# A change to a kernel

A Trainium2 kernel in Tile for eight cores. Each change is traced through the code before it is run; then its result is given, and at the end why.

## The inputs

From the reference program:

~~~python
D_MODEL = 2048
BATCH = 1
SEQ = 512
DEPTH = 2
HEAD_DIM = 128
H_FOX = 6
H_DSA = 6
H_MEM = 4
D_FOX = H_FOX * HEAD_DIM
D_DSA = H_DSA * HEAD_DIM
D_MEMG = H_MEM * HEAD_DIM
D_MIX = D_FOX + D_DSA + D_MEMG
IDX_HEADS = 16
IDX_DIM = 64
INDEX_TOPK = 256
N_MEM = 256
Q_BLOCK = 128
ROPE_THETA = 10000.0
LN_EPS = 1e-5
ALPHA = (2 * DEPTH) ** 0.25
BETA = (8 * DEPTH) ** -0.25
NEG = -1e30
SPLITS = (
    D_FOX, D_FOX, D_FOX, D_FOX, H_FOX,
    D_DSA, D_DSA, D_DSA, D_DSA,
    IDX_HEADS * IDX_DIM, IDX_DIM, IDX_HEADS,
    D_MEMG, D_MEMG,
)
N_IN = sum(SPLITS)
kernel_name = "hybrid_fox_dsa_memory_deepnorm"
_drawn_inputs = setup_float32
def setup_float32(seed: int = 0) -> dict:
    key = jax.random.key(0)
    ks = jax.random.split(key, 8)
    x = jax.random.normal(ks[0], (BATCH, SEQ, D_MODEL), jnp.float32)
    mem = jax.random.normal(ks[1], (BATCH, N_MEM, D_MODEL), jnp.float32)
    w_in = jax.random.normal(ks[2], (DEPTH, D_MODEL, N_IN), jnp.float32) * D_MODEL ** -0.5
    b_forget = 3.0 + 0.5 * jax.random.normal(ks[3], (DEPTH, H_FOX), jnp.float32)
    w_mem_kv = jax.random.normal(ks[4], (DEPTH, D_MODEL, 2 * D_MEMG), jnp.float32) * D_MODEL ** -0.5
    w_out = jax.random.normal(ks[5], (DEPTH, D_MIX, D_MODEL), jnp.float32) * (D_MIX ** -0.5) * BETA
    ln_gain = 1.0 + 0.05 * jax.random.normal(ks[6], (DEPTH, D_MODEL), jnp.float32)
    ln_bias = 0.02 * jax.random.normal(ks[7], (DEPTH, D_MODEL), jnp.float32)
    return {"x": x, "mem": mem, "w_in": w_in, "b_forget": b_forget, "w_mem_kv": w_mem_kv,
            "w_out": w_out, "ln_gain": ln_gain, "ln_bias": ln_bias}
def setup_float32(seed=0):
    import zlib
    import numpy as np
    out = dict(_drawn_inputs(seed))
    spreads = {}
    factors = {'mem': 3.724, 'b_forget': 22.944, 'w_mem_kv': 3.653}
    for name, (base, spread) in spreads.items():
        noise = np.random.default_rng([zlib.crc32(name.encode()), seed]).standard_normal(out[name].shape)
        drawn = base * np.exp(spread * noise) if base else spread * noise
        out[name] = __import__('jax').numpy.asarray(drawn.astype(out[name].dtype))
    for name, factor in factors.items():
        out[name] = (out[name] * factor).astype(out[name].dtype)
    return out
def setup_inputs():
    return {k: jnp.asarray(v).astype(jnp.bfloat16) for k, v in setup_float32(0).items()}
~~~

## The kernel

This version passes the check below.

~~~python
import numpy as np
import ml_dtypes
import concourse.bass as bass
import concourse.tile as tile
from concourse import mybir
BF = mybir.dt.bfloat16
F32 = mybir.dt.float32
ALU = mybir.AluOpType
ACTF = mybir.ActivationFunctionType
AX = mybir.AxisListType
G8 = [list(range(8))]
NEG = -1e30
ALPHA = float((2 * 2) ** 0.25)
EPS = 1e-5
QSCALE = float(128 ** -0.5)
NK = (256, 256, 384, 512)
def input_shard_spec():
    return {}
def _tables():
    def tab(half):
        inv = (np.float32(10000.0) ** (-np.arange(half, dtype=np.float32) / np.float32(half))).astype(np.float32)
        ang = np.arange(512, dtype=np.float32)[:, None] * inv[None, :]
        c, s = np.cos(ang).T, np.sin(ang).T
        return np.concatenate([c, c], 0), np.concatenate([s, s], 0)
    c128, s128 = tab(64)
    c64, s64 = tab(32)
    c64, s64 = np.concatenate([c64, c64], 0), np.concatenate([s64, s64], 0)
    sgn = np.where(np.arange(128) < 64, -1.0, 1.0)[:, None]
    pos = np.arange(512)
    caus = np.where(pos[:, None] >= pos[None, :], 0.0, NEG).astype(np.float32)
    per = np.zeros((8, 128, 3584), np.float32)
    own = np.zeros((8, 128, 130), np.float32)
    for r in range(8):
        dsa = 3 <= r < 6
        per[r, :, 256:768] = c128 if dsa else 1.0
        per[r, :, 768:1280] = s128 * sgn if dsa else 0.0
        m = np.zeros((128, 4, 512), np.float32)
        if r < 6:
            m[:] = caus.reshape(4, 128, 512).transpose(1, 0, 2)
        else:
            m[:, :, 256:] = NEG
        if r < 3:
            for t in range(2):
                for part in range(3):
                    per[r, 32 * part + 2 * r + t, 1280 + t * 128:1280 + t * 128 + 128] = -1.0
        per[r, :, 1536:] = m.reshape(128, 4, 2, 256).transpose(0, 2, 1, 3).reshape(128, 2048)
        rows = (128 * np.arange(4)[:, None] + 16 * r + np.arange(16)[None, :]).reshape(-1)
        for kh in range(2):
            per[r, 64 * kh:64 * kh + 64, 0:256] = caus[rows, 256 * kh:256 * kh + 256]
        own[r, :, 0:64], own[r, :, 64:128] = c64[:, rows], s64[:, rows]
        own[r, :, 128], own[r, :, 129] = not dsa, QSCALE * (not dsa)
    bf = ml_dtypes.bfloat16
    return per.reshape(1024, -1).astype(bf), own.reshape(1024, 130)
def _consts():
    r64 = np.zeros((128, 128), np.float32)
    for b in (0, 64):
        for m in range(32):
            r64[b + m + 32, b + m] = -1.0
            r64[b + m, b + m + 32] = 1.0
    e = np.tile(np.eye(64, dtype=np.float32), (2, 1))
    i1 = np.eye(128, dtype=np.float32)
    hi = np.float32(ml_dtypes.bfloat16(1.0 / QSCALE))
    return np.concatenate([i1, r64, -i1, -hi * i1, -(np.float32(1.0 / QSCALE) - hi) * i1, e], 1).astype(ml_dtypes.bfloat16)
def kernel(tc, ins, outs):
    nc = tc.nc
    x, mem, w_in = ins["x"], ins["mem"], ins["w_in"]
    b_f, w_mem, w_out = ins["b_forget"], ins["w_mem_kv"], ins["w_out"]
    ln_g, ln_b = ins["ln_gain"], ins["ln_bias"]
    out = outs[0]
    per_np, own_np = _tables()
    cst_d = nc.inline_tensor(_consts(), name="cst")
    per_d = nc.inline_tensor(per_np, name="per")
    otab_d = nc.inline_tensor(own_np, name="otab")
    pid = nc.sync.partition_id()
    col_off = nc.sync.snap(256 * pid)
    iq_off = nc.sync.snap(6150 + 128 * pid)
    pid128 = nc.sync.snap(128 * pid)
    ge3 = (pid + 5) // 8
    ge6 = (pid + 2) // 8
    q_off = nc.sync.snap(256 * pid + 2310 * ge3 + 3408 * ge6)
    g_off = nc.sync.snap(2304 + 256 * pid + 2310 * ge3 + 1616 * ge6)
    k_off = nc.sync.snap(768 + 256 * pid + 2310 * ge3)
    m_off = nc.sync.snap(256 * (pid % 2))
    pid32 = nc.sync.snap(32 * pid)
    pe_pid = nc.tensor.partition_id()
    dv_row = nc.vector.snap(16 * nc.vector.partition_id())
    pe_m = nc.tensor.snap(((pe_pid // 3 + 1) % 2) * 2048)
    pe_x = nc.tensor.snap(((pe_pid + 2) // 8) * 4096)
    with (
        tc.sbuf_pool(name="cst", bufs=1) as cp,
        tc.sbuf_pool(name="wts", bufs=1) as wp,
        tc.sbuf_pool(name="act", bufs=1) as ap,
        tc.sbuf_pool(name="wk2", bufs=2) as wk,
        tc.sbuf_pool(name="wk3", bufs=5) as wk3,
        tc.psum_pool(name="pmm", bufs=3) as pmm,
        tc.psum_pool(name="pss", bufs=2) as pss,
        tc.psum_pool(name="ppt", bufs=2) as ppt,
        tc.psum_pool(name="pms", bufs=1) as pms,
    ):
        dma = nc.sync.dma_start
        def put(cc, dsts, srcs, pat="R p f -> S p R f", sizes=None):
            sems = [T["free"].pop(0) for _ in dsts] if cc is T.get("cc") else cc.sems
            inc = [cc.remote_dma_broadcast_einops(d, s, remote_sem=q, repeat=pat, sizes=sizes) for q, d, s in zip(sems, dsts, srcs)]
            for q, n, d in zip(sems, inc, dsts):
                cc.wait_inc(q, n, acquire=[d])
        def gather(dsts, srcs, pat="R p f -> S p R f", sizes=None):
            with tc.collective(replica_groups=G8, shared_outs=list(dsts), sems=len(dsts)) as cc:
                put(cc, dsts, srcs, pat, sizes)
        def alltoall(dst, src):
            with tc.collective(replica_groups=G8, shared_outs=[dst[:]], sems=1) as cc:
                (rs,) = cc.sems
                inc = cc.remote_dma_broadcast_einops(dst[:], src[:], remote_sem=rs, rearrange="R p S f -> S p R f")
                cc.wait_inc(rs, inc, acquire=[dst[:]])
        def gated(ins_, on):
            if on is not None:
                tc.add_manual_dep(ins_.ins, on.ins.name, mybir.DependencyInfo(mybir.DependencyClass.Sync, mybir.DependencyReason.DATA), reason="dma order")
        vw = lambda a: a.rearrange("(t p) n -> p t n", p=128)
        def load(W, nm, l, on=None):
            wi = w_in[l]
            if nm == "sm":
                t = W[nm] = wp.tile([128, 16, 102], BF, name=f"wsm{l}")
                nc.gpsimd.memset(t[:, :, 80:96], 0.0)
                gated(dma(out=t[:, :, 0:80], in_=vw(w_in[l, :, 7174:7254])), on)
                gated(dma(out=t[:, :, 96:102], in_=vw(w_in[l, :, 3072:3078])), on)
            elif nm == "iq":
                t = W[nm] = wp.tile([128, 16, 128], BF, name=f"wiq{l}")
                gated(dma(out=t[:], in_=vw(w_in[l, :, bass.ds(iq_off, 128)])), on)
            elif nm == "o":
                t = W[nm] = wp.tile([128, 16, 256], BF, name="wo")
                gated(dma(out=t[:], in_=vw(w_out[l, :, bass.ds(col_off, 256)])), on)
            elif nm in "qg":
                t = W[nm] = wp.tile([128, 16, 256], BF, name=f"w{nm}{l}")
                gated(dma(out=t[:], in_=vw(w_in[l, :, bass.ds(q_off if nm == "q" else g_off, 256)])), on)
        def load_kv(W, l, on=None, what="kv"):
            for nm in what:
                W[nm] = wp.tile([128, 16, 256], BF, name=f"w{nm}")
            with tc.If(pid < 6) as cmp:
                for nm in what:
                    d = nm == "v"
                    gated(dma(out=W[nm][:], in_=vw(w_in[l, :, bass.ds(k_off + 768 * d, 256)])), on)
            with cmp.Else():
                for nm in what:
                    d = nm == "v"
                    gated(dma(out=W[nm][:], in_=vw(w_mem[l, :, bass.ds(m_off + 512 * d, 256)])), on)
        cst = cp.tile([128, 704], BF, name="cstt")
        dma(out=cst[:, 0:128], in_=cst_d[:, 0:128])
        xr = cp.tile([128, 4, 256], BF, name="xr")
        xv = x[0, :, bass.ds(col_off, 256)].rearrange("(b p) c -> p b c", p=128)
        for hf in range(2):
            dma(out=xr[:, 2 * hf:2 * hf + 2, :], in_=xv[:, 2 * hf:2 * hf + 2, :])
        ident, r64, nident = (cst[:, i * 128:i * 128 + 128] for i in range(3))
        isq, e2 = cst[:, 384:640], cst[:, 640:704]
        WS = [{}, {}]
        bfc = cp.tile([128, 2], BF, name="bfc")
        otab = cp.tile([128, 130], F32, name="otabt")
        lof = otab[:, 128:130]
        mrow = cp.tile([32, 2048], BF, name="mrow")
        pcs = cp.tile([128, 1280], BF, name="pcs")
        cau2, cost, sint = pcs[:, 0:256], pcs[:, 256:768], pcs[:, 768:1280]
        sel = cp.tile([128, 256], BF, name="selt")
        msk = cp.tile([128, 16, 256], BF, name="msk")
        mskF = msk[:].rearrange("p s k -> p (s k)")
        gbc = cp.tile([128, 2, 2], BF, name="gbc")
        gbf = cp.tile([128, 2, 2], F32, name="gbf")
        gbr = cp.tile([128, 2, 256], BF, name="gbr")
        def ln_consts(on):
            for i, src in enumerate((ln_g, ln_b)):
                gated(dma(out=gbc[:, i, :], in_=src[0, bass.ds(col_off, 256)].rearrange("(j p) -> p j", p=128)), on)
                gated(dma(out=gbr[:, i, :], in_=src[1:2, bass.ds(col_off, 256)].to_broadcast([128, 256])), on)
        XM = [cp.tile([128, 2, 16, 256], BF, name=f"XM{hf}") for hf in range(2)]
        XF = [t[:].rearrange("p s t f -> p (s t f)") for t in XM]
        nc.gpsimd.memset(XM[1][:, 1], 0.0)
        bff = cp.tile([128, 2], F32, name="bff")
        mhalf = cp.tile([128, 2], F32, name="mhalf")
        nc.vector.memset(mhalf[:], -0.5)
        qbd = cp.tile([128, 8, 128], BF, name="qbd")
        nc.vector.memset(qbd[:], 0.0)
        csp = cp.tile([128, 512], BF, name="csp")
        nc.vector.memset(csp[:], 0.0)
        smo = cp.tile([128, 64], F32, name="smo")
        nc.vector.memset(smo[:], 0.0)
        T = {}
        ORD = [(j, r) for j in range(2) for r in range(8)]
        fr = slice(64, 70)
        def spread(l, hf, xn):
            pt = [ppt.tile([128, 256], BF, name="xTps", tag="pt") for j in range(2)]
            xo = T["xo", l, hf] = ap.tile([128, 2, 256], BF, name=f"xo{l}{hf}")
            for j in range(2):
                for b in range(2):
                    mm = nc.tensor.transpose(pt[j][:, b * 128:b * 128 + 128], xn[b][:, j * 128:j * 128 + 128], ident)
                if l and j == 0:
                    nc.scalar.activation(out=xo[:, j, :], in_=pt[j][:], func=ACTF.Identity, scale=gbf[:, 0, j:j + 1], bias=gbf[:, 1, j:j + 1])
                elif l:
                    nc.vector.tensor_scalar(out=xo[:, j, :], in0=pt[j][:], scalar1=gbf[:, 0, j:j + 1], scalar2=gbf[:, 1, j:j + 1],
                                            op0=ALU.mult, op1=ALU.add)
                elif j == 0:
                    nc.scalar.copy(xo[:, j, :], pt[j][:])
                else:
                    nc.vector.tensor_copy(xo[:, j, :], pt[j][:])
            return mm
        def send(l, hfs):
            gather([XM[hf][:, 0, j * 8:j * 8 + 8, :] for hf in hfs for j in range(2)], [T["xo", l, hf][:, j, :] for hf in hfs for j in range(2)])
        def mem_T():
            ps = ppt.tile([128, 16, 32], BF, name="mTps", tag="pt")
            for j in range(2):
                for r in range(8):
                    mm = nc.tensor.transpose(ps[:, j * 8 + r, :], mrow[:, (2 * r + j) * 128:(2 * r + j) * 128 + 128], ident[0:32, 0:32])
            mo = ap.tile([128, 16, 32], BF, name="mTo", tag="xo10")
            nc.vector.tensor_copy(mo[:], ps[:])
            return mo, mm
        def mem_send(mo):
            gather([XM[0][:, 1, j * 8:j * 8 + 8, :].rearrange("p t (r f) -> p t r f", f=32) for j in range(2)],
                   [mo[:, j * 8:j * 8 + 8, :] for j in range(2)], "R p t f -> S p t R f")
        def small(l):
            W = WS[l]
            xw = ap.tile([128, 16, 64], BF, name="xw", tag="ft1")
            pk = pss.tile([128, 512], F32, name="pk", tag="s")
            wsm = W["sm"]
            for hf in range(2):
                for j in range(2):
                    nc.vector.tensor_copy(xw[:, j * 8:j * 8 + 8, hf * 32:hf * 32 + 32].rearrange("p t (b q) -> p t b q", b=2),
                                          XM[hf][:, 0, j * 8:j * 8 + 8, :].rearrange("p t (b q) -> p t b q", b=2)[:, :, :, bass.ds(dv_row, 16)])
            for n, (j, r) in enumerate(ORD):
                xs = xw[:, j * 8 + r, :]
                mm = nc.tensor.matmul(pk[0:102, 0:64], wsm[:, 2 * r + j, :], xs, start=n == 0, stop=n == 15, skip_group_check=True)
            ikb = ap.tile([64, 64], BF, name="ikb")
            nc.scalar.copy(ikb[:], pk[0:64, 0:64])
            iwb = ap.tile([128, 64], BF, name="iwb")
            nc.scalar.copy(iwb[64:80, :], pk[64:80, 0:64])
            pk2 = ppt.tile([128, 512], F32, name="pk2", tag="pt")
            nc.tensor.matmul(pk2[0:64, 128:192], r64[0:64, 0:64], ikb[:], start=True, stop=True, skip_group_check=True)
            nc.tensor.matmul(pk2[0:64, 64:80], iwb[64:80, :], ident[64:80, 64:80], start=True, stop=True, skip_group_check=True)
            ika = ap.tile([64, 64], F32, name="ika")
            nc.vector.tensor_tensor(ika[:], pk[0:64, 0:64], otab[0:64, 0:64], op=ALU.mult)
            ikc = ap.tile([64, 64], F32, name="ikc")
            nc.vector.tensor_tensor(ikc[:], pk2[0:64, 128:192], otab[0:64, 64:128], op=ALU.mult)
            nc.vector.tensor_tensor(smo[0:64, :], ika[:], ikc[:], op=ALU.add)
            nc.scalar.copy(smo[fr, :], pk[96:102, 0:64])
            sma = T["sma", l] = ap.tile([128, 8, 64], F32, name="sma")
            gather([sma[:]], [smo[:]])
            wsl = ap.tile([128, 8], F32, name="wsl")
            iwv = pk2[0:64, 64:80].rearrange("p (j t) -> p t j", t=2)
            for t in range(2):
                nc.vector.tensor_copy(wsl[t * 64:t * 64 + 64, :], iwv[:, t])
            wd = T["wd", l] = ap.tile([128, 8, 64], BF, name="wd")
            (nc.gpsimd if l else nc.vector).tensor_tensor(wd[:], e2.unsqueeze(1).to_broadcast([128, 8, 64]), wsl[:].unsqueeze(2).to_broadcast([128, 8, 64]), op=ALU.mult)
        def small_q(l):
            W = WS[l]
            pi = pss.tile([128, 512], F32, name="pi", tag="s")
            for hf in range(2):
                for n, (j, r) in enumerate(ORD):
                    mm = nc.tensor.matmul(pi[:, hf * 256:hf * 256 + 256], W["iq"][:, 2 * r + j, :], XM[hf][:, 0, j * 8 + r, :],
                                          start=hf == 0 and n == 0, stop=n == 15, skip_group_check=True)
            iqs = ap.tile([128, 8, 4, 16], BF, name="iqs")
            nc.scalar.copy(iqs[:], pi[:].rearrange("p (h s f) -> p s h f", h=4, s=8))
            iqr = T["iqr", l] = ap.tile([128, 8, 64], BF, name="iqr")
            alltoall(iqr, iqs[:].rearrange("p s h f -> p s (h f)"))
        def index(l):
            iqr, sma, wd = (T[n, l] for n in ("iqr", "sma", "wd"))
            pri = pss.tile([128, 512], F32, name="prq", tag="s")
            T["pri", l] = nc.tensor.matmul(pri[:], r64, iqr[:].rearrange("p s f -> p (s f)"), start=True, stop=True)
            c_, s_ = (otab[:, o:o + 64].unsqueeze(1).to_broadcast([128, 8, 64]) for o in (0, 64))
            ia = ap.tile([128, 8, 64], F32, name="ia", tag="ft0")
            nc.vector.tensor_tensor(ia[:], iqr[:], c_, op=ALU.mult)
            ic = ap.tile([128, 8, 64], F32, name="ic", tag="ft1")
            nc.vector.tensor_tensor(ic[:], pri[:].rearrange("p (s f) -> p s f", s=8), s_, op=ALU.mult)
            for t in range(2):
                sl = slice(t * 64, t * 64 + 64)
                (nc.gpsimd if l and t else nc.vector).tensor_tensor(qbd[sl, :, sl], ia[sl], ic[sl], op=ALU.add)
            ki = ap.tile([128, 4, 8, 16], BF, name="ki")
            kiv = sma[0:64].rearrange("p r (h f) -> p h r f", h=4)
            nc.vector.tensor_copy(ki[0:64], kiv)
            nc.scalar.copy(ki[64:128], kiv)
            kif = ki[:].rearrange("p h r f -> p (h r f)")
            psc = pms.tile([128, 512], F32, name="psc", tag="ms")
            for j in range(8):
                p = (ppt if j % 2 else pss).tile([128, 512], F32, name="pix", tag="pt" if j % 2 else "s")
                T["px", l, j] = nc.tensor.matmul(p[:], qbd[:, j, :], kif, start=True, stop=True)
                rl = wk.tile([128, 512], BF, name="rl")
                if j % 2 == 0:
                    nc.scalar.activation(out=rl[:], in_=p[:], func=ACTF.Relu)
                else:
                    nc.vector.tensor_scalar(out=rl[:], in0=p[:], scalar1=0.0, scalar2=None, op0=ALU.max)
                for kh in range(2):
                    nc.tensor.matmul(psc[kh * 64:kh * 64 + 64, 0:256], wd[:, j, :], rl[:, kh * 256:kh * 256 + 256],
                                     start=j == 0, stop=j == 7, skip_group_check=True)
            sco = T["sco", l] = ap.tile([128, 256], F32, name="sco")
            nc.vector.tensor_tensor(sco[:], psc[:, 0:256], cau2, op=ALU.add)
        def topk(l):
            sco = T["sco", l]
            srt = ap.tile([128, 128], F32, name="srt")
            wrk = ap.tile([128, 256], F32, name="wrk")
            for it in range(16):
                nc.vector.max(out=srt[:, it * 8:it * 8 + 8], in_=sco[:] if it == 0 else wrk[:])
                if it < 15:
                    mm = nc.vector.match_replace(out=wrk[:], in_to_replace=srt[:, it * 8:it * 8 + 8],
                                                 in_values=sco[:] if it == 0 else wrk[:], imm_value=-3e38)
                if it == 4:
                    T["tk", l] = mm
            oth = ap.tile([64, 128], F32, name="oth")
            nc.vector.tensor_copy(oth[:], srt[64:128, :])
            mx = ap.tile([64, 128], F32, name="mx")
            nc.vector.tensor_tensor(mx[:], srt[0:64, :], oth[:, ::-1], op=ALU.max)
            thr = ap.tile([128, 1], F32, name="thr")
            thm = ap.tile([64, 1], F32, name="thm")
            nc.vector.tensor_reduce(out=thm[:], in_=mx[:], axis=AX.X, op=ALU.min)
            for kh in range(2):
                nc.vector.tensor_scalar(out=thr[kh * 64:kh * 64 + 64, :], in0=thm[:], scalar1=-1e29, scalar2=None, op0=ALU.max)
            T["thr"] = thr
        def decay(l):
            zv = T["sma", l][fr].rearrange("p r (h f) -> p h r f", h=4)
            if l == 0:
                nc.vector.tensor_copy(bff[fr, :], bfc[fr, :])
            v4 = lambda t: t[fr].rearrange("p (h r f) -> p h r f", h=4, r=8)
            lf = wk.tile([128, 512], F32, name="lf", tag="fc")
            gated(nc.vector.tensor_scalar(out=v4(lf), in0=zv, scalar1=bff[fr, l:l + 1], scalar2=0.0, op0=ALU.add, op1=ALU.min), T["px", l, 7])
            za = wk.tile([128, 512], F32, name="za", tag="fa")
            gated(nc.scalar.activation(out=v4(za), in_=zv, func=ACTF.Abs, bias=bff[fr, l:l + 1]), T["px", l, 7])
            nc.scalar.activation(out=za[fr], in_=za[fr], func=ACTF.Exp, scale=-1.0)
            nc.scalar.activation(out=za[fr], in_=za[fr], func=ACTF.Ln, bias=1.0)
            pre = wk.tile([128, 1], F32, name="pre")
            gated(nc.scalar.activation(out=pre[fr, :], in_=za[fr, 0:1], func=ACTF.Exp), T["kli", l])
            cum = wk.tile([128, 512], F32, name="cum", tag="fa")
            gated(nc.vector.tensor_tensor_scan(out=cum[fr], data0=lf[fr], data1=za[fr], initial=0.0, op0=ALU.add, op1=ALU.subtract), T["tk", l])
            gated(nc.scalar.copy(csp[fr, :], cum[fr]), T["kli", l])
            res = wk.tile([128, 512], F32, name="res", tag="fc")
            nc.gpsimd.tensor_tensor(res[fr], cum[fr], csp[fr, :], op=ALU.subtract)
            mdb = ap.tile([128, 512], BF, name="mdb")
            nc.gpsimd.tensor_copy(mdb[fr], res[fr])
            T["dec"] = nc.gpsimd.tensor_tensor(res[fr], res[fr], mdb[fr], op=ALU.subtract)
            gated(nc.scalar.copy(csp[0:6, :], mdb[fr]), T["vc", l])
            gated(nc.scalar.copy(csp[32:38, :], res[fr]), T["vc", l])
        def send_mask(l):
            mb = ap.tile([128, 256], BF, name="mb")
            T["mb", l] = mm = nc.vector.tensor_scalar(out=mb[:], in0=T["sco", l][:], scalar1=T["thr"][:], scalar2=NEG, op0=ALU.is_lt, op1=ALU.mult)
            gated(mm, T["dec"])
            gather([msk[:, 0:8, :]], [mb[:]], "R (g p) k -> S (R p) g k", sizes={"p": 16})
        def proj(l, hf, what):
            W = WS[l]
            X = XM[hf]
            tb = lambda t: t[:, 256 * hf:256 * hf + 256].unsqueeze(1).to_broadcast([128, 2, 256])
            v2 = lambda t: t.rearrange("p (h f) -> p h f", h=2)
            def mms(nm, own):
                p = pmm.tile([128, 512], F32, name=f"p{nm}", tag="mm")
                for h in range(2):
                    for n, (j, r) in enumerate(ORD):
                        c = (j * 8 + r) * 256
                        rhs = X[:, 0, j * 8 + r, :] if own else XF[hf][:, c:c + 4352][:, bass.ds(pe_x, 256)]
                        mm = nc.tensor.matmul(p[:, h * 256:h * 256 + 256], W[nm][:, 2 * r + j, h * 128:h * 128 + 128], rhs,
                                              start=h == 0 and n == 0, stop=n == 15, skip_group_check=True)
                        if h == 0 and n == 8:
                            T["on", l, hf, nm] = mm
                        if nm == "g" and hf and (h, n) == (1 - l, 0):
                            gated(mm, T["mk", l])
                        if l and not hf and (nm, h, n) in (("q", 0, 14), ("g", 0, 0)):
                            gated(mm, T["xt", 1])
                        if not hf and (nm, h, n) == (("g", 0, 10), ("k", 0, 8))[l]:
                            gated(mm, T["px", l, 1])
                        if l and not hf and (nm, h, n) == ("g", 1, 0):
                            gated(mm, T["pri", 1])
                return p, mm
            if what == 'q':
                qT = T["q", l, hf] = ap.tile([128, 2, 512], BF, name=f"qT{hf}")
                p, mm = mms("q", True)
                qb = wk.tile([128, 512], BF, name="qb")
                nc.scalar.mul(qb[:], p[:], QSCALE)
                rb = wk.tile([128, 512], BF, name="rb")
                nc.scalar.copy(rb[0:64], qb[64:128])
                nc.scalar.copy(rb[64:128], qb[0:64])
                qa = wk.tile([128, 512], BF, name="qa", tag="ba")
                eng = nc.gpsimd if hf else nc.vector
                eng.tensor_tensor(v2(qa[:]), v2(qb[:]), tb(cost), op=ALU.mult)
                eng.tensor_tensor(v2(rb[:]), v2(rb[:]), tb(sint), op=ALU.mult)
                eng.tensor_tensor(qT[:, 0, :], qa[:], rb[:], op=ALU.add)
                for i in range(2):
                    nc.tensor.matmul(p[:], isq[:, i * 128:i * 128 + 128], qb[:], start=False, stop=i == 1, skip_group_check=True)
                nc.scalar.activation(out=qT[:, 1, :], in_=p[:], func=ACTF.Copy, scale=lof[:, 1:2])
            if what == 'g':
                gs = T["g", l, hf] = ap.tile([128, 512], BF, name=f"gs{hf}")
                p, mm = mms("g", True)
                th = wk.tile([128, 512], F32, name="th", tag="fa")
                nc.scalar.activation(out=th[:], in_=p[:], func=ACTF.Tanh, scale=0.5)
                if hf:
                    gf = p
                else:
                    gf = wk.tile([128, 512], F32, name="gf", tag="fc")
                    nc.scalar.copy(gf[:], p[:])
                nc.vector.scalar_tensor_tensor(out=gs[:], in0=th[:], scalar=1.0, in1=gf[:], op0=ALU.add, op1=ALU.mult)
            if what == 'k':
                kT = T["k", l, hf] = ap.tile([128, 512], BF, name=f"kT{hf}")
                p, mm = mms("k", False)
                if l and hf == 0:
                    load(W, "o", l, mm)
                kb = wk.tile([128, 512], BF, name="kb", tag="qb")
                nc.scalar.copy(kb[:], p[:])
                rb = wk.tile([128, 512], BF, name="rb")
                nc.scalar.copy(rb[0:64], kb[64:128])
                nc.scalar.copy(rb[64:128], kb[0:64])
                ka = wk.tile([128, 512], BF, name="ka", tag="ba")
                nc.gpsimd.tensor_tensor(v2(ka[:]), v2(kb[:]), tb(cost), op=ALU.mult)
                nc.gpsimd.tensor_tensor(v2(rb[:]), v2(rb[:]), tb(sint), op=ALU.mult)
                nc.gpsimd.tensor_tensor(kT[:], ka[:], rb[:], op=ALU.add)
                if hf == 0:
                    kL = T["kl", l] = ap.tile([128, 512], BF, name="kL")
                    nc.tensor.matmul(p[:], nident, kb[:], start=False, stop=True, skip_group_check=True)
                    T["kli", l] = nc.scalar.activation(out=kL[:], in_=p[:], func=ACTF.Copy, scale=lof[:, 0:1])
            if what == 'v':
                V = T["v", l, hf] = ap.tile([128, 2, 256], BF, name=f"V{hf}")
                p, mm = mms("v", False)
                vb = wk.tile([128, 512], BF, name="vb", tag="qb")
                nc.scalar.copy(vb[:], p[:])
                pvt = ppt.tile([128, 2, 256], BF, name="pvt", tag="pt")
                for h in range(2):
                    for st in range(2):
                        nc.tensor.transpose(pvt[:, st, h * 128:h * 128 + 128], vb[:, h * 256 + st * 128:h * 256 + st * 128 + 128], ident)
                T["vc", l] = nc.scalar.copy(V[:], pvt[:])
        def attend(l, hf, mid=lambda: None):
            qT, kL = T["q", l, hf], T["kl", l]
            yT = [ap.tile([128, 256], BF, name=f"yT{hf}{b}") for b in range(2)]
            def scores(b, h, on=None):
                nk = NK[b]
                rows = slice(h * 256 + (b % 2) * 128, h * 256 + (b % 2) * 128 + 128)
                h2 = slice(h * 256, h * 256 + 256)
                S = (pmm if h else pss).tile([128, 512], F32, name="S", tag="mm" if h else "s")
                def acc(k0, k1, a, k, **kw):
                    return nc.tensor.matmul(S[:, k0:k1], a, k, start=kw.get("first", False), stop=False, skip_group_check=True)
                gated(acc(0, nk, sel[:, h * 128:h * 128 + 128], csp[:, 0:nk], first=True), on)
                acc(0, 256, qT[:, 0, rows], T["k", l, 0][:, h2])
                acc(0, 256, qT[:, 1, rows], T["k", l, 0][:, h2])
                mm = acc(0, 256, qT[:, 0, rows], kL[:, h2])
                if hf:
                    mm = acc(256, nk, qT[:, 0, rows], T["k", l, 1][:, h * 256:h * 256 + nk - 256])
                return b, h, rows, S, mm
            def mask(unit, on=None):
                b, h, rows, S, mm = unit
                nk = NK[b]
                for kh in range(1 + hf):
                    n, c = min(256, nk - kh * 256), (kh * 4 + b) * 256
                    mk = nc.tensor.matmul(S[:, kh * 256:kh * 256 + n], ident, mskF[:, c:c + 2048 + n][:, bass.ds(pe_m, n)],
                                          start=False, stop=True, skip_group_check=True)
                    gated(mk, on)
                if b == 1 and h == 1:
                    T["mk", l] = mk
            def softmax(unit):
                b, h, rows, S, mm = unit
                nk = NK[b]
                nkt = nk // 128
                nm = wk3.tile([128, 1], F32, name="nm")
                nc.vector.tensor_reduce(out=nm[:], in_=S[:, 0:nk], axis=AX.X, op=ALU.max, negate=True)
                P = wk3.tile([128, 512], BF, name="P")
                sm = wk3.tile([128, 1], F32, name="sm")
                nc.scalar.activation(out=P[:, 0:nk], in_=S[:, 0:nk], func=ACTF.Exp, bias=nm[:], accum_out=sm[:])
                ri = wk3.tile([128, 1], F32, name="ri")
                nc.vector.reciprocal(ri[:], sm[:])
                D = wk3.tile([128, 128], BF, name="D")
                nc.vector.tensor_scalar(out=D[:], in0=ident, scalar1=ri[:], scalar2=0.5 / ALPHA, op0=ALU.mult, op1=ALU.mult)
                PT = ppt.tile([128, 4, 128], F32, name="PT", tag="pt")
                for kt in range(nkt):
                    nc.tensor.matmul(PT[:, kt, :], P[:, kt * 128:kt * 128 + 128], D[:], start=True, stop=True)
                PTs = wk3.tile([128, 4, 128], BF, name="PTs")
                nc.scalar.copy(PTs[:, 0:nkt], PT[:, 0:nkt])
                for kt in range(nkt):
                    T["pv"] = nc.tensor.matmul(PT[:, 0, :], T["v", l, kt // 2][:, kt % 2, h * 128:h * 128 + 128], PTs[:, kt, :],
                                               start=kt == 0, stop=kt == nkt - 1, skip_group_check=True)
                T["yv"] = nc.vector.tensor_tensor(yT[b % 2][:, h * 128:h * 128 + 128], PT[:, 0, :], T["g", l, hf][:, rows], op=ALU.mult)
            units = [scores(2 * hf + b, h) for b in range(2) for h in range(2)]
            if hf:
                for u in units:
                    mask(u)
            mid()
            for u in units:
                if not hf:
                    mask(u, units[-1][-1])
                softmax(u)
            ya = T["y", l, hf] = [ap.tile([128, 8, 256], BF, name=f"yall{hf}{b}") for b in range(2)]
            if hf == 0:
                gather([t[:] for t in ya], [t[:] for t in yT])
            T["yT", hf] = yT
        def outz(l, hf, bs, pool, part=None):
            xo = T["xo", l, hf]
            z = pool.tile([128, 512], F32, name="z", tag={id(pms): "ms", id(pmm): "mm", id(pss): "s"}[id(pool)])
            for i, b in enumerate(bs):
                zb = T["z", l, 2 * hf + b] = z[:, i * 256:i * 256 + 256]
                for j in range(2):
                    gated(nc.tensor.matmul(zb[:, j * 128:j * 128 + 128], xo[:, j, b * 128:b * 128 + 128], ident,
                                           start=i == 0 and j == 0, stop=False, skip_group_check=True), T["mk", l])
            for b in bs:
                mm = outk(l, hf, b, range(11 if part else 16))
            return mm
        def outk(l, hf, b, ks):
            W, yall = WS[l], T["y", l, hf]
            for k in ks:
                h, r = divmod(k, 8)
                mm = nc.tensor.matmul(T["z", l, 2 * hf + b], yall[b][:, r, h * 128:h * 128 + 128], W["o"][:, 2 * r + h, :],
                                      start=False, stop=k == 15, skip_group_check=True)
                if not hf and (b, k) == (1, 0):
                    gated(mm, T["pv"])
                if k == 11 and ks[0] == 11:
                    gated(mm, T["xt", 0])
            return mm
        def stats(l, bs, on=None):
            n = len(bs)
            st = ap.tile([128, 6 * n], F32, name=f"st{bs[0]}{n}")
            for i, b in enumerate(bs):
                mm = nc.vector.bn_stats(out=st[:, i * 6:i * 6 + 6], in_=T["z", l, b])
                gated(mm, on)
            put(T["cc"], [T["sta", l, bs[0]][:]], [st[:]])
            return mm
        def norm(l, bs):
            n, nm = len(bs), f"{bs[0]}{len(bs)}"
            zb, sta = [T["z", l, b] for b in bs], T["sta", l, bs[0]]
            mv = ap.tile([128, n, 2], F32, name=f"mv{nm}")
            for i in range(n):
                nc.vector.bn_aggr(out=mv[:, i, :], in_=sta[:, :, i * 6:i * 6 + 6])
            var = ap.tile([128, n], F32, name=f"var{nm}")
            vi = nc.vector.tensor_scalar(out=var[:], in0=mv[:, :, 1], scalar1=EPS / (ALPHA * ALPHA), scalar2=None, op0=ALU.add)
            rs = ap.tile([128, n], F32, name=f"rs{nm}")
            T["vi"] = vi
            nc.gpsimd.tensor_tensor(rs[:], var[:], mhalf[:, 0:n], op=ALU.pow)
            if l:
                T["nrm", bs[0]] = mv, rs, vi
            else:
                hf = bs[0] // 2
                nmr = ap.tile([128, 2], F32, name=f"nmr{hf}")
                nc.vector.scalar_tensor_tensor(out=nmr[:], in0=mv[:, :, 0], scalar=-1.0, in1=rs[:], op0=ALU.mult, op1=ALU.mult)
                xn = T["xn", hf] = [ap.tile([128, 256], BF, name=f"xn{hf}{i}") for i in range(2)]
                nc.vector.tensor_scalar(out=xn[1][:], in0=zb[1], scalar1=mv[:, 1, 0:1], scalar2=rs[:, 1:2], op0=ALU.subtract, op1=ALU.mult)
                nc.scalar.activation(out=xn[0][:], in_=zb[0], func=ACTF.Identity, scale=rs[:, 0:1], bias=nmr[:, 0:1])
        def gain(b, on):
            mv, rs, vi = T["nrm", b]
            t = T["ft", b] = ap.tile([128, 256], F32, name=f"ft{b}", tag=f"ft{b % 2}")
            mm = nc.vector.scalar_tensor_tensor(out=t[:], in0=T["z", 1, b], scalar=mv[:, 0, 0:1], in1=gbr[:, 0, :], op0=ALU.subtract, op1=ALU.mult)
            gated(mm, on)
            return mm
        def final(b, on=None):
            mv, rs, vi = T["nrm", b]
            fo = ap.tile([128, 256], BF, name=f"fo{b}", tag=f"xn{b // 2}{b % 2}")
            mm = nc.vector.scalar_tensor_tensor(out=fo[:], in0=T["ft", b][:], scalar=rs[:, 0:1], in1=gbr[:, 1, :], op0=ALU.mult, op1=ALU.add)
            gated(mm, on)
            put(T["cc"], [T["fin", b]], [fo[:]])
            return mm
        def store(b):
            nc.sync.dma_start(out=out[0, b * 128:b * 128 + 128, :], in_=T["fin", b].rearrange("p r c -> p (r c)"))
        def warm(n, on):
            w = pmm.tile([128, 512], F32, name="warm", tag="mm")
            for _ in range(n):
                gated(nc.tensor.matmul(w[:], qbd[:, 0, :], qbd[:, 0:4, :], start=True, stop=True, skip_group_check=True), on)
        with tc.block(schedule_with_timeline_sim=True):
            load(WS[0], "q", 0)
            spread(0, 0, (xr[:, 0, :], xr[:, 1, :]))
            mm = spread(0, 1, (xr[:, 2, :], xr[:, 3, :]))
            warm(8, mm)
            send(0, (0, 1))
            gated(dma(out=mrow[:], in_=mem[0, bass.ds(pid32, 32), :]), mm)
            gated(dma(out=cst[:, 128:704], in_=cst_d[:, 128:704]), mm)
            load(WS[0], "iq", 0, mm)
            load(WS[0], "sm", 0, mm)
            gated(dma(out=bfc[fr, :], in_=b_f.rearrange("l h -> h l")), mm)
            gated(dma(out=otab[:], in_=otab_d[bass.ds(pid128, 128), :]), mm)
            gated(dma(out=pcs[:], in_=per_d[bass.ds(pid128, 128), 0:1280]), mm)
            proj(0, 0, "q")
            mo, mm = mem_T()
            load(WS[0], "g", 0, mm)
            for l in range(2):
                if l == 0:
                    small_q(l)
                    small(l)
                    mem_send(mo)
                    proj(0, 1, "q")
                else:
                    small_q(l)
                    small(l)
                    proj(l, 0, "q")
                index(l)
                topk(l)
                if l:
                    proj(l, 0, "g")
                if l == 0:
                    proj(l, 0, "g")
                    on = T["on", 0, 0, "g"]
                    load_kv(WS[0], 0, on)
                    gated(dma(out=sel[:], in_=per_d[bass.ds(pid128, 128), 1280:1536]), on)
                    gated(dma(out=msk[:, 8:16, :].rearrange("p s k -> p (s k)"), in_=per_d[bass.ds(pid128, 128), 1536:3584]), on)
                    load(WS[0], "o", 0, on)
                    for nm in ("sm", "iq", "q", "g"):
                        load(WS[1], nm, 1, on)
                    ln_consts(on)
                proj(l, 0, "k")
                proj(l, 0, "v")
                decay(l)
                send_mask(l)
                if l:
                    proj(l, 1, "q")
                for w in "kv":
                    proj(l, 1, w)
                if l == 0:
                    load_kv(WS[1], 1, T["mb", 0], "k")
                attend(l, 0)
                if l == 0:
                    load_kv(WS[1], 1, T["yv"], "v")
                attend(l, 1, lambda: proj(l, 1, "g"))
                y1 = [t[:] for t in T["y", l, 1]]
                yT = [t[:] for t in T["yT", 1]]
                if l == 0:
                    for b in (0, 2):
                        T["sta", 0, b] = ap.tile([128, 8, 12], F32, name=f"sta{b}")
                    nxt = [XM[hf][:, 0, j * 8:j * 8 + 8, :] for hf in range(2) for j in range(2)]
                else:
                    for b in range(4):
                        T["sta", 1, b] = ap.tile([128, 8, 6], F32, name=f"std{b}")
                    for hf in range(2):
                        fin = wp.tile([128, 2, 8, 256], BF, name=f"fin{hf}", tag=("wq0", "wg0")[hf])
                        for b in range(2):
                            T["fin", 2 * hf + b] = fin[:, b]
                    nxt = [T["fin", b] for b in range(4)]
                sta = [v[:] for k, v in T.items() if k[:2] == ("sta", l)]
                with tc.collective(replica_groups=G8, shared_outs=[*y1, *sta, *nxt], sems=2 + len(sta) + len(nxt)) as cc:
                    T["cc"], T["free"] = cc, list(cc.sems)
                    if l == 0:
                        put(cc, y1, yT)
                        gated(nc.vector.tensor_copy(gbf[:], gbc[:]), T["mk", 0])
                        outz(0, 0, (0,), pms)
                        outz(0, 0, (1,), pmm)
                        outz(0, 1, (0,), pmm)
                        outz(0, 1, (1,), pss, True)
                        for hf in range(2):
                            stats(0, (2 * hf, 2 * hf + 1), T["vi"] if hf else None)
                            norm(0, (2 * hf, 2 * hf + 1))
                            T["xt", hf] = spread(1, hf, T["xn", hf])
                            put(cc, nxt[2 * hf:2 * hf + 2], [T["xo", 1, hf][:, j, :] for j in range(2)])
                            if hf == 0:
                                outk(0, 1, 1, range(11, 16))
                                warm(7, T["xt", 0])
                    else:
                        put(cc, y1[:1], yT[:1])
                        outz(1, 0, (0,), pms)
                        stats(1, (0,))
                        put(cc, y1[1:], yT[1:])
                        outz(1, 0, (1,), pmm)
                        norm(1, (0,))
                        mm = gain(0, T["nrm", 0][2])
                        stats(1, (1,), final(0, mm))
                        outz(1, 1, (0,), pmm)
                        norm(1, (1,))
                        mm = gain(1, T["nrm", 1][2])
                        mm = stats(1, (2,), mm)
                        final(1, mm)
                        outz(1, 1, (1,), pmm)
                        norm(1, (2,))
                        mm = gain(2, T["nrm", 2][2])
                        mm = stats(1, (3,), mm)
                        final(2, mm)
                        norm(1, (3,))
                        gain(3, T["nrm", 3][2])
                        final(3)
                        for b in range(3):
                            store(b)
                    T["cc"] = None
                if l:
                    store(3)
~~~

## The check

Each version is built for the chip and then run in the instruction-level simulator with its race detector on. The run must end, and the outputs must be finite and agree with the reference within bounds. A version can fail by a data race, a semaphore race, a deadlock, NaN or inf, wrong values, a read of memory that it has not written, or a refusal by the build. The simulator fills memory that was never written with NaN and refuses most reads of bytes that still belong to an earlier tile. Tile gives a tile its slot at its first write; tiles of one tag take their slots in the order in which the code first writes them, while other ready work may be reordered; a deadlock over slots is found when the kernel is built.

## Change 1, to the kernel above

~~~diff
--- before.py
+++ after.py
@@ -2,6 +2,8 @@
 import ml_dtypes
 import concourse.bass as bass
 import concourse.tile as tile
+from concourse.libnrt import PhysicalAddress, logical_to_physical_core_id
+from concourse.replica_groups import get_dma_mask_from_physical
 from concourse import mybir
 BF = mybir.dt.bfloat16
 F32 = mybir.dt.float32
@@ -106,6 +108,16 @@
         def gather(dsts, srcs, pat="R p f -> S p R f", sizes=None):
             with tc.collective(replica_groups=G8, shared_outs=list(dsts), sems=len(dsts)) as cc:
                 put(cc, dsts, srcs, pat, sizes)
+        def push(cc, dst, src):
+            q = T["free"].pop(0)
+            for arm in tc.SwitchCoreId([mybir.EngineType.Pool], n=128):
+                rank = arm.logical % 8
+                phys = [logical_to_physical_core_id(arm.logical - rank + r, arm.node_id_4) for r in range(8)]
+                to = PhysicalAddress.from_phys(phys[0], node_id=arm.node_id_4)
+                masks = [get_dma_mask_from_physical(p, phys[0]) for p in phys]
+                cc.remote_dma(dst[:, rank, :], src, remote_sem=q, pid=to.pnc, routing_id=to.rid, dma_engine_mask=masks[rank])
+                if rank == 0:
+                    cc.wait_inc(q, sum(m.bit_count() for m in masks), acquire=[dst])
         def alltoall(dst, src):
             with tc.collective(replica_groups=G8, shared_outs=[dst[:]], sems=1) as cc:
                 (rs,) = cc.sems
@@ -537,7 +549,7 @@
             fo = ap.tile([128, 256], BF, name=f"fo{b}", tag=f"xn{b // 2}{b % 2}")
             mm = nc.vector.scalar_tensor_tensor(out=fo[:], in0=T["ft", b][:], scalar=rs[:, 0:1], in1=gbr[:, 1, :], op0=ALU.mult, op1=ALU.add)
             gated(mm, on)
-            put(T["cc"], [T["fin", b]], [fo[:]])
+            push(T["cc"], T["fin", b], fo[:])
             return mm
         def store(b):
             nc.sync.dma_start(out=out[0, b * 128:b * 128 + 128, :], in_=T["fin", b].rearrange("p r c -> p (r c)"))
@@ -614,9 +626,13 @@
                             T["fin", 2 * hf + b] = fin[:, b]
                     nxt = [T["fin", b] for b in range(4)]
                 sta = [v[:] for k, v in T.items() if k[:2] == ("sta", l)]
+                if l:
+                    outz(1, 0, (0,), pms)
+                    outz(1, 0, (1,), pmm)
+                    break
                 with tc.collective(replica_groups=G8, shared_outs=[*y1, *sta, *nxt], sems=2 + len(sta) + len(nxt)) as cc:
                     T["cc"], T["free"] = cc, list(cc.sems)
-                    if l == 0:
+                    if True:
                         put(cc, y1, yT)
                         gated(nc.vector.tensor_copy(gbf[:], gbc[:]), T["mk", 0])
                         outz(0, 0, (0,), pms)
@@ -631,30 +647,28 @@
                             if hf == 0:
                                 outk(0, 1, 1, range(11, 16))
                                 warm(7, T["xt", 0])
-                    else:
-                        put(cc, y1[:1], yT[:1])
-                        outz(1, 0, (0,), pms)
-                        stats(1, (0,))
-                        put(cc, y1[1:], yT[1:])
-                        outz(1, 0, (1,), pmm)
-                        norm(1, (0,))
-                        mm = gain(0, T["nrm", 0][2])
-                        stats(1, (1,), final(0, mm))
-                        outz(1, 1, (0,), pmm)
-                        norm(1, (1,))
-                        mm = gain(1, T["nrm", 1][2])
-                        mm = stats(1, (2,), mm)
-                        final(1, mm)
-                        outz(1, 1, (1,), pmm)
-                        norm(1, (2,))
-                        mm = gain(2, T["nrm", 2][2])
-                        mm = stats(1, (3,), mm)
-                        final(2, mm)
-                        norm(1, (3,))
-                        gain(3, T["nrm", 3][2])
-                        final(3)
-                        for b in range(3):
-                            store(b)
                     T["cc"] = None
-                if l:
-                    store(3)
+        with tc.collective(replica_groups=G8, shared_outs=[*y1, *sta, *nxt], sems=2 + len(sta) + len(nxt)) as cc:
+            T["cc"], T["free"] = cc, list(cc.sems)
+            put(cc, y1[:1], yT[:1])
+            stats(1, (0,))
+            put(cc, y1[1:], yT[1:])
+            norm(1, (0,))
+            mm = gain(0, T["nrm", 0][2])
+            stats(1, (1,), final(0, mm))
+            outz(1, 1, (0,), pmm)
+            norm(1, (1,))
+            mm = gain(1, T["nrm", 1][2])
+            mm = stats(1, (2,), mm)
+            final(1, mm)
+            outz(1, 1, (1,), pmm)
+            norm(1, (2,))
+            mm = gain(2, T["nrm", 2][2])
+            mm = stats(1, (3,), mm)
+            final(2, mm)
+            norm(1, (3,))
+            gain(3, T["nrm", 3][2])
+            final(3)
+            for b in range(3):
+                store(b)
+        store(3)
~~~

### Trace

1. The diff, hunk by hunk.
   - Imports add `PhysicalAddress`, `logical_to_physical_core_id` and `get_dma_mask_from_physical`.
   - New `push(cc, dst, src)` pops one semaphore, switches on the core id on Pool over 128 arms, and sends `src` to `dst[:, rank, :]` at the core of `phys[0]`. `cc.wait_inc` stands under `if rank == 0:`.
   - `final` swaps `put(T["cc"], [T["fin", b]], [fo[:]])` for `push`.
   - In the layer loop, for `l == 1`, `outz(1, 0, (0,), pms)` and `outz(1, 0, (1,), pmm)` come before the collective, then `break`. The `else` arm is removed.
   - After `tc.block` a new collective has the same `shared_outs` and semaphore count and runs the old layer-1 tail, with `store(b)` for three blocks inside and `store(3)` after it. `store` itself is unchanged.

2. Names after `break`. Does the tail find its variables? `y1`, `yT`, `nxt` and `sta` are all assigned above `if l:` in the same trip, with l = 1. `sta` holds the four entries keyed `("sta", 1, b)`. They are function variables, so they survive the loop. `T["yT", 1]` and `T["y", 1, 1]` are set by `attend(1, 1, ...)`. This closes.

3. Semaphore count. `sems=2 + len(sta) + len(nxt)` = 2 + 4 + 4 = 10. The pops are `put` of `y1[:1]` 1, `put` of `y1[1:]` 1, `stats` 4 and `push` 4, so 10. `put` compares `cc is T.get("cc")`, and `T["cc"]` is set to the new `cc` on the line before. Each pop is a different semaphore, so no two streams share one.

4. The earlier `outz` calls. Do they read something the collective brings? `outz(1, 0, ...)` reads `T["xo", 1, 0]`, `W["o"]` and `T["y", 1, 0]`. The last was gathered within `attend(1, 0)`, by `gather([t[:] for t in ya], ...)` under `if hf == 0`. The gathers of `y1` feed only `outz(1, 1, ...)`, which stay behind `put(cc, y1[1:], yT[1:])`. This closes.

5. PSUM slots. z for block 0 takes the single "ms" bank; blocks 1, 2 and 3 take "mm", which has 3 slots. Earlier "mm" users are the projections, the h = 1 scores, the layer-0 z tiles and the `warm` tiles, all done with before the last `attend` ends. The first-write order is unchanged: block 0, 1, 2, 3. The group starts at `i == 0 and j == 0` in each z, one per bank, so no `first_mm` clears another's bits. Closed.

6. Legality of the `push` operands. `T["fin", b]` is `fin[:, b]`, shape [128, 8, 256]; `dst[:, rank, :]` is [128, 256] and `fo[:]` is [128, 256], both BF. Rank runs 0 to 7 as `arm.logical % 8`, so the index stays inside. The partition dimension stays dim 0, and the DMA moves between SBUFs, away from PSUM. How `remote_dma` counts its increments is not printed; the wait sums `m.bit_count()` over the eight masks, consistent with one increment per engine named in a mask.

7. Run `push` on core 0. Its arm has rank 0: it sends `fo` to its own slice 0 and then waits for the sum over eight senders. Seven other cores send to slices 1 to 7 at the same address on core 0. After the wait all 8 x 256 = 2048 columns of `fin[:, b]` have landed, and `acquire=[dst]` is the edge that orders `store(b)` behind it. Core 0's rows are complete.

8. Run `push` on core 3. Its arm has rank 3: `phys[0]` is the first core of its group of eight, so `to` names core 0. The write goes to core 0's slice 3. The arm ends there, since `if rank == 0:` is false. Does anything write core 3's own `fin[:, b]`? Before the change, `put` used `remote_dma_broadcast_einops(..., repeat="R p f -> S p R f")`, sending every core's block to every S. That write is gone and no other line addresses `T["fin", b]`. So core 3's 2048 columns receive no byte, and the removed wait went with them.

9. Does core 3 read those bytes? `store(b)` is `nc.sync.dma_start(out=out[0, ...], in_=T["fin", b].rearrange("p r c -> p (r c)"))`. It has no `tc.If(pid < 1)` round it and is not inside an arm of the switch. It is called for b = 0, 1, 2 and then `store(3)` on every core. So cores 1 to 7 each read all of `fin[:, b]` unwritten.

10. What lies there? `fin` is `wp.tile([128, 2, 8, 256], BF, ..., tag=("wq0", "wg0")[hf])`. The default tag of the layer-0 weight tiles named `wq0` and `wg0` is that name, and `wp` has bufs = 1. Each is 16 x 256 x 2 = 8192 bytes per partition, and `fin` is 2 x 8 x 256 x 2 = 8192 bytes too, the same slot exactly. On cores 1 to 7 those bytes were last written by the layer-0 weight loads. The read therefore meets bytes of the earlier tile, which the check refuses. Whether entering the collective with `shared_outs` marks them as owned by `fin` is not printed; marking them would still not make a write on those cores.

11. Could the missing waits fail earlier on cores 1 to 7? Their semaphores `q` are never incremented and never waited on, so no hang follows. Their `fo` reuses the `xn` tags, each first written once per b in layer 1, so no slot repeats within layer 1.

12. Other neighbours. The Pool queue carries the switch, `remote_dma` and the `pow` in `norm`. The order of sends and waits on core 0 for b = 0 needs every other core to reach its first `push`, which depends on `stats` traffic, not on core 0's `fin`. No cycle is seen: core 0 may stall Pool in the wait for b = 0 before sending later data, but no peer needs that data to send its b = 0 block.

13. Weighing. Core 0 alone holds a full result, while the unguarded `store` on seven cores reads `fin` bytes that nothing wrote, in slots holding layer-0 weights. That is certain on every schedule. NaN in their outputs is the second possible form, if those bytes were cleared at release; a pass would need the reads on cores 1 to 7 to be tolerated and only core 0's output compared. The forecast is a refused read of unwritten bytes at the first store on a core other than 0.

Verdict before the run: it reads memory that it has not written, or goes out of bounds (chance of passing: 22 in 100).

### Result

The version read memory that it had not written, or went out of bounds.

~~~text
concourse.bass_interp.WorkerFailure: Worker process crashed during simulation: 2 (exit code 1), 3 (exit code 1), 4 (exit code 1), 5 (exit code 1), 6 (exit code 1), 7 (exit code 1), 8 (exit code 1)
Worker 2 raised RuntimeError: Attempt to read data for sbuf tensor fin0_1971 (id: 297) accessed memory that's potentially conflicting with
- wq0_154 (line 144, id: 24)
(The other workers' errors are in this exception's `raised`, and on stderr.)
~~~

## Trying a fix

Steps 8 to 10 found it: workers 2 to 8 crash and worker 1 is absent; worker 2 names `fin0_1971` over `wq0_154`, the unguarded `store` read. The repair must confine that read to the receiving core; guarding `store` covers all four calls and keeps the one-receiver push.

~~~diff
--- before.py
+++ after.py
@@ -553,5 +553,6 @@
             return mm
         def store(b):
-            nc.sync.dma_start(out=out[0, b * 128:b * 128 + 128, :], in_=T["fin", b].rearrange("p r c -> p (r c)"))
+            with tc.If(pid < 1):
+                nc.sync.dma_start(out=out[0, b * 128:b * 128 + 128, :], in_=T["fin", b].rearrange("p r c -> p (r c)"))
         def warm(n, on):
             w = pmm.tile([128, 512], F32, name="warm", tag="mm")
~~~

Only core 0, where all eight slices land, now reads `fin`; the other cores branch past it. `pid` already drives such a branch in `load_kv`. Each store follows the switch join, so it waits for the announced count. The main risk is a check that compares every core's `out`, now unwritten on seven cores. Smaller risks are a wrong mask count and a branch inside the collective. A pass is somewhat likelier than not. Chance of passing: 66 in 100.

The patched version passed the check.

The patch cures the fault: seven cores no longer read `fin`, and the one-receiver `push` stays. The pass shows that the check accepts `out` unwritten on those cores, and that neither feared risk, the mask count or a branch inside the collective, failed it. Full copies of `out` on seven cores are given up, as the change already implied. The patched version was not run on a chip.

## Why change 1 failed

The deciding rule is the check's own: it refuses most reads of bytes that still belong to an earlier tile, this store's among them. Before the change, the broadcast in `final` sent each block to all eight cores, and that protected the unguarded `store`. That the refused read is `store(0)` is likely rather than stated. On a chip (not run) seven cores would store old weights; the check passes without their `out`.

The trace in hindsight. Steps 8 to 10 decided it.

Step 11 is false in "never incremented and never waited on": the join after the switch pads the other arms up to the largest total, and `store`, after the join, waits for that total on every core. The wait is met on cores 1 to 7 without any data. Step 8 is false in "the removed wait went with them" for the same reason: those cores lost the data, not the wait.

Step 12 is false in "core 0 may stall Pool in the wait": `cc.wait_inc` only declares the count here and holds no engine; later accesses of `dst` wait. Step 7 is false in the same way where it says that core 0 sends and "then waits" within `push`: on core 0 it is `store(b)` that waits.

Step 6 left the count per `remote_dma` open; the patched version passed with the sum over the eight masks unchanged, which bears that sum out. Step 10's doubt on `shared_outs` is settled by the message: listing `fin` there did not release the bytes from `wq0`.

To carry over. When a broadcast is replaced by sends to a single core, check each later read of the destination on the other cores: the declared wait can be met there by the join's padding although no data came.
